# A change to a kernel

A Trainium2 kernel in raw Bass. Each change is traced through the code before it is run; then its result is given, and at the end why.

## The inputs

From the reference program:

~~~python
D_MODEL = 2048
BATCH = 1
SEQ = 256
DEPTH = 2
N_A = DEPTH // 2
N_B = DEPTH - N_A
SSM_WIDTH = D_MODEL
SSM_GROUP = 16
SSM_GROUPS = SSM_WIDTH // SSM_GROUP
SSM_STATE = 64
N_HEADS = 16
N_KV = 4
HPG = N_HEADS // N_KV
HEAD_DIM = D_MODEL // N_HEADS
ATT_WIDTH = N_HEADS * HEAD_DIM
N_BRANCH = 3
CMP_LEN = 32
CMP_STRIDE = 16
SEL_LEN = 64
SEL_TOPK = 16
WINDOW = 512
WIN_QBLOCK = 128
SEL_QCHUNK = 32
SEL_BONUS = 1e3
NEG = -1e30
EPS = 1e-6
DEPTH_2 = 1
GDN_HEADS = 8
GDN_HEAD_DIM = 128
GDN_WIDTH = GDN_HEADS * GDN_HEAD_DIM
GDN_CONV = 4
GDN_CHUNK = 64
MOBA_HEADS = 8
MOBA_HEAD_DIM = 128
MOBA_WIDTH = MOBA_HEADS * MOBA_HEAD_DIM
MOBA_BLOCK = 256
MOBA_TOPK = 3
MOBA_Q_CHUNK = 16
REL_BUCKETS = 32
REL_MAX_DIST = 2048
D_FF = ((8 * D_MODEL // 3 + 255) // 256) * 256
PROJ_SPLITS = (GDN_WIDTH,) * 4 + (GDN_HEADS,) * 2 + (MOBA_WIDTH,) * 3 + (D_MODEL,) * 2
D_PROJ = sum(PROJ_SPLITS)
RMS_EPS = 1e-6
NEG_INF = -1e30
_drawn_inputs = setup_inputs
def setup_inputs(seed=0):
    out = dict(first_inputs(seed))
    for name, value in second_inputs(seed + 1).items():
        if name != "x":
            out[name + "_2"] = value
    return out
def setup_inputs(seed=0):
    import zlib
    import numpy as np
    out = dict(_drawn_inputs(seed))
    spreads = {}
    factors = {'norm_g': 8.0,
     'mod_b': 8.0,
     'ssm_lam_re': 8.0,
     'ssm_b_glu': 8.0,
     'kv_norm_g': 8.0,
     'kv_mod_b': 8.0,
     'cmp_pe': 8.0,
     'cmp_b1': 8.0,
     'cmp_b2': 26.499,
     'q_norm_w_2': 6.084,
     'k_norm_w_2': 5.703}
    for name, (base, spread) in spreads.items():
        noise = np.random.default_rng([zlib.crc32(name.encode()), seed]).standard_normal(out[name].shape)
        drawn = base * np.exp(spread * noise) if base else spread * noise
        out[name] = __import__('jax').numpy.asarray(drawn.astype(out[name].dtype))
    for name, factor in factors.items():
        out[name] = (out[name] * factor).astype(out[name].dtype)
    return out
~~~

## The kernel

This version passes the check below. Parts that the changes do not touch are left out, as marked.

~~~python
import math
from contextlib import ExitStack
import numpy as np
import concourse.bass as bass
import concourse.mybir as mybir
F32 = mybir.dt.float32
ALU = mybir.AluOpType
ACT = mybir.ActivationFunctionType
AX_X = mybir.AxisListType.X
ds = bass.ds
P = 128
T = 256
TT = T // P
D = 2048
KD = D // P
QUARTER = KD // 4
RING = 4
SLOT_COLS = 256
SLOT = KD * SLOT_COLS
# ... lines 20 to 24 left out
GH, CH = 8, 64
# ... lines 26 to 41 left out
for _name, _n in COLS:
    COL[_name] = (sum(n for _, n in COLS[:len(COL)]), _n)
NCOLS = sum(n for _, n in COLS)
CONSTS = [("ident", 128), ("causal", 256), ("cum", 128), ("same", 128), ("decay_neg", 128),
          ("strict", 64), ("cmp_neg", 30), ("cmp_one", 30), ("iota", 256)]
CON = {}
# ... lines 48 to 64 stand in the diff
LBASE = {n: sum(c for _, c in LATE[:k]) for k, (n, _) in enumerate(LATE)}
LCOUNT = dict(LATE)
LSLOTS = sum(c for _, c in LATE)
EARLY = sum(n for _, n in ORDER)
SPLIT = {"zc": range(8), "o": range(1, 8), "ga": range(1, 8), "gb": range(4), "gb2": range(4),
         "bra": range(1, 8), "brb": (1, 2, 3, 5, 6), "out2": range(1, 8)}
SPLITS = [(n, k) for n, _ in LATE if n in SPLIT for k in SPLIT[n]]
# ... lines 72 to 75 left out
def build(nc, t):
    ctx = ExitStack()
    with ctx:
        def sb(name, shape):
            return ctx.enter_context(nc.sbuf_tensor(name, shape, F32))
        def sem(name):
            return ctx.enter_context(nc.semaphore(name))
        ring = sb("ring", [P, RING, SLOT])
        xT = sb("xT", [P, KD, T])
        hT = sb("hT", [P, KD, T])
        arena = sb("arena", [P, 6 * 4096])
# ... lines 87 to 93 left out
        w_gate = sb("w_gate", [P, KD, 48])
        w_beta = sb("w_beta", [P, KD, 16])
# ... lines 96 to 100 left out
        mod = sb("mod", [P, 128])
        gain = sb("gain", [P, KD])
        rstd = sb("rstd", [P, T])
        small = sb("small", [P, 328])
        bank = [ctx.enter_context(nc.psum_tensor(f"bank{k}", [P, 512], F32)) for k in range(RING)]
        aux = ctx.enter_context(nc.psum_tensor("aux", [P, 2048], F32))
        def B(k, lo=0, n=4096):
            return arena[:, 4096 * k + lo:4096 * k + lo + n]
        def tiles(ap):
            return ap.rearrange("p (j n) -> p j n", n=T)
        def col(name, lo=0, n=None):
            o, m = COL[name]
            return cols[:, o + lo:o + lo + (m - lo if n is None else n)]
# ... lines 114 to 116 left out
        ident = cst("ident")
        def A(k, lo=0, n=512):
            return aux[:, 512 * k + lo:512 * k + lo + n]
# ... lines 120 to 123 left out
        SH0, SC0, GT0, KSH, KSC, SH1, SC1, GT1 = (mod[:, 16 * k:16 * k + 16] for k in range(8))
        cols_in = sem("cols_in")
        x_in = sem("x_in")
        x_again = sem("x_again")
        params_in = sem("params_in")
        weights_in = [sem(f"weights_in{k}") for k in range(RING)]
        products = sem("products")
        slot_free = [sem(f"slot_free{k}") for k in range(RING)]
        acc_ready = sem("acc_ready")
        acc_used = sem("acc_used")
        c_ready = sem("c_ready")
# ... lines 135 to 141 stand in the diff
        h_ready = sem("h_ready")
        x_ready = sem("x_ready")
        stored = sem("stored")
        def wait_free(eng, n, r):
            eng.wait_ge(slot_free[n % RING], r + n // RING + 1)
        def wait_landed(eng, n, r):
            eng.wait_ge(weights_in[n % RING], 16 * r + 16 * (n // RING + 1))
        def load(sp, n, r, src):
            dst, from_ = src
            wait_free(sp, n, r)
# ... lines 152 to 159 stand in the diff
                    for x, (n, r) in enumerate(mod_slots(name, i, p)):
                        load(sp, n, r, mod_src(i, 2 * PAIRS[name] + 2 * p + x))
                for p in range(2):
                    for k in (2 * p, 2 * p + 1):
                        n, r = place(name, i, k)
                        load(sp, n, r, src(i, k))
                        if k % 2 == 0:
                            rows(p)
        def tiles_of(name, count=SLOT):
            view = t["t_" + name]
            def src(i, k):
                from_ = view[k:k + 1] if isinstance(i, int) and i == 0 else view[ds(4 * i + k, 1)]
                return (lambda slot: slot[:, 0:count]), from_.rearrange("o p n -> (o p) n")
            return src
        def steps(eng, name, body, count=None):
            count = DENSE[name] if count is None else count
            if count // 4 > 1:
                with eng.Fori(0, count // 4) as i:
                    for k in range(4):
                        body(i, k)
            else:
                for k in range(count - count % 4):
                    body(0, k)
            for k in range(count - count % 4, count):
                body(0, k)
# ... lines 185 to 190 stand in the diff
            wait_landed(pe, n, r)
            wait_free(pe, n, r)
            return n % RING
        def dense(pe, name, act, kd=KD, ready=None):
            def body(i, k):
                s = slot_ready(pe, name, i, k)
                w = ring[:, s, :].rearrange("p (j n) -> p j n", n=SLOT_COLS)
                for f in range(2):
                    for j in range(kd):
                        if ready and k == 0 and f == 0 and j % ready[2] == 0:
                            pe.wait_ge(ready[0], ready[1] + j // ready[2] + 1)
                        last = nc.tensor.matmul(bank[s][:, T * f:T * f + T], w[:, j, P * f:P * f + P], act[:, j, :],
                                                start=j == 0, stop=j == kd - 1)
                last.then_inc(products, 1)
            if name not in TURNS:
                steps(pe, name, body)
                return
            pairs = DENSE[name] // 2
            for m in range(DENSE[name]):
                body(m // 4, m % 4)
# ... lines 211 to 216 stand in the diff
            for f in range(2):
                for j in range(KD):
                    if ready and f == 0 and j % QUARTER == 0:
                        pe.wait_ge(ready[0], ready[1] + j // QUARTER + 1)
                    last = nc.tensor.matmul(bank[s][:, T * f:T * f + T], w[:, j, P * f:P * f + P], act[:, j, :],
                                            start=j == 0, stop=j == KD - 1)
            last.then_inc(products, 1)
        def dense_piece(s, act, first, count):
# ... lines 225 to 229 left out
            if first + count == 2 * KD:
                last.then_inc(products, 1)
        def dense_rows(pe, name, act):
            def body(i, k):
# ... lines 234 to 239 left out
                last.then_inc(products, 1)
# ... lines 241 to 244 left out
        def mod_pair(dve, name, i, k):
# ... lines 246 to 260 left out
            for s in (s0, s1):
                nc.vector.nop().then_inc(slot_free[s], 1)
        def mod_columns(pe, name, i, k):
            def column(x, f):
                at = 512 * MOD_BANK[name] + 4 * k + 2 * x + f
                return aux[:, slice(8 * i + at, 8 * i + at + 1) if isinstance(i, int) else ds(8 * i + at, 1)]
            pe.wait_ge(acc_ready, 2 * i + TURNS[name] + k + 1)
            for x in range(2):
                for f in range(2):
                    last = nc.tensor.matmul(column(x, f), ACC[name][:, k % 2, x, P * f:P * f + P], ones[:, 0:1],
                                            start=True, stop=True)
            last.then_inc(acc_used, 1)
# ... lines 273 to 280 left out
            nc.vector.tensor_tensor(mod[:, at:at + 16], A(MOD_BANK[name], 0, 16), col("mod_b", at, 16), ALU.add)
            dve.drain()
        def mod_rows(n, out):
            w = ring[:, n % RING, :].rearrange("p (j n) -> p j n", n=SLOT_COLS)
            for a in range(KD // 4):
                for q in range(4):
                    j = 4 * a + q
                    last = nc.tensor.matmul(out[32 * q:32 * q + 32, :], c_act[:, j:j + 1].to_broadcast([P, 32]), w[:, j, :],
                                            start=a == 0, stop=a == KD // 4 - 1)
            last.then_inc(rows_ready_m, 1)
        def mod_row_columns(stage, dst):
            for f in range(2):
                last = nc.tensor.matmul(dst[:, f:f + 1], stage[:, P * f:P * f + P], sel[:], start=True, stop=True)
            last.then_inc(cols_ready, 1)
        def product_ready(act, name, i, k):
            act.wait_ge(products, 4 * i + PBASE[name] + k + 1)
            act.wait_ge(params_in, 16 * N_PARAMS)
            n, r = place(name, i, k)
            return n % RING
        def loop_wait(act, sem, value):
            act.wait_ge(sem, value)
            act.wait_ge(params_in, 16 * N_PARAMS)
        def drain_to(act, name, dst, func=ACT.Copy, scale=1.0):
            def body(i, k):
                s = product_ready(act, name, i, k)
                at = slice(2 * k, 2 * k + 2) if isinstance(i, int) else ds(8 * i + 2 * k, 2)
                nc.scalar.activation(dst[:, at, :], bank[s][:].rearrange("p (f n) -> p f n", f=2), func,
                                     scale=scale).then_inc(slot_free[s], 1)
            steps(act, name, body)
        def wait_drained(eng, name):
            n = BASE[name] + COUNT[name] - 1
            eng.wait_ge(slot_free[n % RING], n // RING + 2)
        SQUARES = {"out": (1, B(1), None), "o": (9, B(0), B(3)), "out2": (17, B(1), None)}
        def act_mean_square(act, sq):
            act.wait_ge(x_ready, 1)
            nc.scalar.activation(sq, xT[:].rearrange("p j n -> p (j n)"), ACT.Square).then_inc(sq_ready, 1)
            act_root(act, 0)
        def act_root(act, k):
            act.wait_ge(ms_ready, k + 1)
            nc.scalar.activation(rstd[:], A(0, 0, T), ACT.Sqrt, scale=1.0 / D, bias=eps[:]).then_inc(std_ready, 1)
# ... lines 321 to 341 left out
        SUMS = {"out": 1, "o": 2, "out2": 3}
# ... lines 343 to 350 left out
        def act_residual(act, name, dst, k):
            first, sq, sq_gain = SQUARES[name]
            o = COL["final_g"][0]
            def body(i, k):
# ... lines 355 to 360 left out
                nc.scalar.activation(to, from_, ACT.Copy).then_inc(slot_free[s], 1)
# ... lines 362 to 403 left out
        GAINED = {"o": B(5), "out2": B(3)}
        gained_ready = sem("gained_ready")
        def pe_ahead(pe, name, w, out):
            x, ready = tiles(GAINED[name]), 8 * (SUMS[name] - 2)
            pe.wait_ge(gained_ready, ready + 7)
            for tiles_, f in ((range(KD - 2), 0), (range(KD - 2), 1), (range(KD - 2, KD), 0), (range(KD - 2, KD), 1)):
                if f == 0 and tiles_[0]:
                    pe.wait_ge(gained_ready, ready + 8)
# ... lines 412 to 424 left out
        def dve_scaled_rows(dve, name, r):
            x = tiles(GAINED[name])
            for q in range(4):
                at = slice(QUARTER * q, QUARTER * q + QUARTER)
                nc.vector.tensor_tensor(hT[:, at, :], x[:, at, :], rep(r, QUARTER), ALU.mult).then_inc(h_ready, 1)
            dve.drain()
        def act_late_residual(act, name, dst, k):
# ... lines 432 to 441 left out
            for s in range(LCOUNT[name]):
                if s in SPLIT[name]:
                    late_keep(act, name, s)
                else:
                    late_drain(act, name, s, two_tiles(dst, s))
# ... lines 447 to 472 left out
        def dve_rstd(dve, k):
            dve.wait_ge(std_ready, k + 1)
            nc.vector.reciprocal(rstd[:], rstd[:])
            dve.drain()
        def dve_modulated(dve, dst, g, scale, shift, r=None, signal=True):
# ... lines 478 to 480 left out
            for q in range(4):
# ... lines 482 to 490 left out
                if signal:
                    last.then_inc(h_ready, 1)
            dve.drain()
        def dve_residual(dve, name, out, gate):
            def body(i, k):
# ... lines 496 to 498 left out
                dve.wait_ge(slot_free[n % RING], r + n // RING + 2)
# ... lines 500 to 527 left out
        def wait_early(eng, s):
            eng.wait_ge(slot_free[s], len(range(s, EARLY, RING)) + 1)
# ... lines 530 to 539 left out
        def late_load(sp, name, k, count=SLOT):
            n = LBASE[name] + k
            if n < LRING:
                wait_early(sp, (EARLY + n) % RING)
            else:
                sp.wait_ge(late_done, n - LRING + 1)
            sp.dma_start(late_raw[n % LRING][:, 0:count], t["t_" + name][k]).then_inc(late_in[n % LRING], 16)
        def late_stream(sp, name, first=0, last=None):
# ... lines 548 to 556 left out
        def late_plain(pe, name, k, act, first=0, count=None, ready=None, rows=False):
# ... lines 558 to 563 left out
            for x in range(first, end):
                f, j = x // kd, x % kd
                if ready and f == 0 and j % QUARTER == 0:
                    pe.wait_ge(ready[0], ready[1] + j // QUARTER + 1)
# ... lines 568 to 591 left out
        def late_split(pe, name, k, x, t_all, halves, first=0, count=None):
# ... lines 593 to 620 left out
        def late_keep(act, name, k):
            n, m = LBASE[name] + k, SPLIT_INDEX[name, k]
            loop_wait(act, late_first, m + 1)
            nc.scalar.copy(join_keep[n % 2], late_bank(n)[0][:, 0:P]).then_inc(late_kept, 1)
        def late_drain(act, name, k, to, func=ACT.Copy, scale=1.0, rows=False):
# ... lines 626 to 629 left out
        def late_act(act, name, k, x, func):
            act.wait_ge(params_in, 16 * N_PARAMS)
# ... lines 632 to 635 left out
        def dve_sums(dve, name, k, parts=(0, 1)):
# ... lines 637 to 639 left out
            if 0 in parts:
                if m == 0:
                    wait_early(dve, (EARLY + LRING) % RING)
# ... lines 643 to 657 left out
        def dve_join(dve, name, k, to):
            v, n, m = nc.vector, LBASE[name] + k, SPLIT_INDEX[name, k]
            one, two = late_bank(n)
            dst = to.rearrange("p f n -> p (f n)")
# ... lines 662 to 703 left out
        o_halves = four(hT[:].rearrange("p j n -> p (j n)"), 8)
        _flat = w_gate[:].rearrange("p j n -> p (j n)")
        h_halves = [con[:, P:9 * P].rearrange("p (j n) -> p j n", n=P),
                    [_flat.rearrange("p (j n) -> p j n", n=P), cmp_w2[:].rearrange("p a (j n) -> p (a j) n", n=P)],
                    h_quarters[0][1],
                    E[:, 1024:2048].rearrange("p (j n) -> p j n", n=P)]
# ... lines 710 to 716 stand in the diff
                             (small[64:128, 0:64], t["log_step"][1:2, :].to_broadcast([64, 64]))):
                sp.dma_start(dst, src).then_inc(cols_in, 16)
            for dst, src in ((con[:, 0:NCON], t["con"]), (xT[:], t["xT"])):
                sp.dma_start(dst, src).then_inc(x_in, 16)
# ... lines 721 to 728 stand in the diff
                sp.dma_start(dst, src).then_inc(params_in, 16)
        def act_start(act):
            for k in range(RING):
                act.nop().then_inc(slot_free[k], 1)
            act.wait_ge(cols_in, 48)
            nc.scalar.activation(c_act[:], col("c"), ACT.Silu).then_inc(c_ready, 1)
        def dve_start(dve):
            nc.vector.memset(ones[:], 1.0)
            nc.vector.memset(eps[:], EPS)
            dve.wait_ge(x_in, 32)
# ... lines 739 to 800 stand in the diff
        dt, mag, turns, c_re, c_im = (small[:, 64 * k:64 * k + 64] for k in range(5))
        mag2 = dt
# ... lines 803 to 811 left out
        bT_kept = sem("bT_kept")
# ... lines 813 to 823 left out
        k0_ready = sem("k0_ready")
# ... lines 825 to 834 left out
        def dve_ssm_params(dve):
# ... lines 836 to 884 left out
            v.tensor_tensor(t1, t2, c_im, ALU.mult)
            v.tensor_tensor(t4, t3, c_im, ALU.mult)
            v.tensor_tensor(t5, t2, c_re, ALU.mult)
            dve.drain()
            v.tensor_tensor(t6, t0, t1, ALU.subtract)
            v.tensor_tensor(t7, t4, t5, ALU.add)
# ... lines 891 to 897 stand in the diff
                v.tensor_tensor(g(re), g(x_re), bc(a_re, 2 * CG), ALU.mult)
# ... lines 899 to 904 stand in the diff
                dve.drain()
                v.tensor_tensor(im, im, tmp, ALU.add)
# ... lines 907 to 922 stand in the diff
                    at = slice(32 * (4 * b + k), 32 * (4 * b + k) + 32)
                    last = nc.tensor.matmul(A(2 + m, 32 * b, 32)[32 * k:32 * k + 32, :], BB[2 + m][:, at], c[:, at],
                                            start=True, stop=True)
            if b == SBLOCKS - 1:
# ... lines 927 to 933 stand in the diff
            dve.drain()
            nc.vector.tensor_tensor(K0, K0, A(3), ALU.subtract)
# ... lines 936 to 940 left out
        def act_trig(act, b):
# ... lines 942 to 950 left out
            nc.scalar.activation(COS[b % 2], COS[b % 2], ACT.Copy, scale=-2.0, bias=1.0).then_inc(trig_ready, 1)
# ... lines 952 to 959 left out
        def act_ssm(act):
            def finish(b):
                act.wait_ge(ysum_ready, b + 1)
                nc.scalar.activation(u_all[:, b, :], u_all[:, b, :], ACT.Gelu_apprx_tanh).then_inc(y_kept, 1)
            for b in range(SBLOCKS):
# ... lines 965 to 968 left out
                if b % 2:
                    i, k, n, m, row, turn = z_place(b)
# ... lines 971 to 978 stand in the diff
            nc.scalar.activation(B(1), B(1), ACT.Silu).then_inc(z_kept, 1)
        def pe_ssm(pe):
# ... lines 981 to 990 left out
            def outputs(b):
# ... lines 992 to 1000 left out
                for m, (c, z, r) in enumerate(((CA_RE, zc, 0), (CA_RE, zs, 1), (CA_IM, zs, 0), (CA_IM, zc, 1))):
                    for k in range(4):
                        rows, at = slice(32 * k, 32 * k + 32), 32 * (4 * b + k)
                        nc.tensor.matmul(y[rows, 1:P], c[:, at:at + 32], z[:, k, r, 0:P - 1], start=False, stop=m == 3)
                for m, (c, z, r) in enumerate(((C_RE, zc, 0), (C_RE, zs, 1), (C_IM, zs, 0), (C_IM, zc, 1))):
                    for k in range(4):
# ... lines 1007 to 1013 stand in the diff
                    outputs(b - 1)
# ... lines 1015 to 1020 left out
                if b % 2 == 0:
                    if m:
                        old, old_turn = row_place(m - 1)
                        wait_free(pe, old + RING, old_turn)
# ... lines 1025 to 1029 left out
            wait_free(pe, row + RING, turn)
            mod_row_columns(rstd[:], z_rows[:, 256 + 14:256 + 16])
        def dve_turns(dve, b):
            dve.wait_ge(turns_ready, b + 1)
            nc.vector.tensor_scalar(ROUNDED, PH, ROUND, ROUND, ALU.add, ALU.subtract).then_inc(rounded, 1)
        def dve_ssm(dve):
# ... lines 1036 to 1040 left out
            v.nop().then_inc(bu_used, 1)
            dve_turns(dve, 1)
            for b in range(SBLOCKS):
# ... lines 1044 to 1067 left out
                v.tensor_tensor(zc[:, :, 0, :], z[:, :, 0, :], co3, ALU.mult)
                v.scalar_tensor_tensor(zc[:, :, 1, :], z[:, :, 1, :], -1.0, co3, ALU.mult, ALU.mult)
# ... lines 1070 to 1076 stand in the diff
        def pool_ssm(pool):
            g = nc.gpsimd
            def turns_of(b):
# ... lines 1080 to 1086 left out
                g.tensor_tensor(PH, PH, ROUNDED, ALU.subtract).then_inc(frac_ready, 1)
            pool.wait_ge(angle_ready, 1)
            pool.wait_ge(x_in, 32)
            pool.wait_ge(h_ready, 4)
# ... lines 1091 to 1100 left out
        def act_glu(act):
            s_all = tiles(B(2))
            def body(i, k):
# ... lines 1104 to 1110 left out
                last.then_inc(slot_free[s], 1)
            steps(act, "glu", body)
        def dve_glu(dve):
            for s in range(DENSE["glu"]):
# ... lines 1115 to 1120 left out
                dve.wait_ge(slot_free[n % RING], r + n // RING + 2)
# ... lines 1122 to 1138 left out
        vg = W[:, 1024:1536].rearrange("p (b t n) -> p b t n", b=2, t=TT)
        vcg = W[0:NCMP, 1536:1664]
# ... lines 1141 to 1147 stand in the diff
        vc_kept = sem("vc_kept")
        gates_ready = sem("gates_ready")
# ... lines 1150 to 1170 left out
        def act_kv(act):
            drain_to(act, "kv", tiles(B(4)))
            def body(i, k):
                s = product_ready(act, "kvrow", i, k)
                nc.scalar.copy(v_row[:, k // 2, :, SLOT_COLS * (k % 2):SLOT_COLS * (k % 2) + SLOT_COLS],
                               bank[s][:].rearrange("p (t n) -> p t n", t=TT)).then_inc(slot_free[s], 1)
            steps(act, "kvrow", body)
        def dve_cmp_in(dve):
            wait_drained(dve, "kv")
# ... lines 1180 to 1185 left out
        def pe_cmp(pe):
            pe.wait_ge(cmp_ready, 1)
            for k in range(2):
# ... lines 1189 to 1194 left out
                last.then_inc(products, 1)
# ... lines 1196 to 1201 left out
        def act_cmp(act):
            for k in range(2):
                s = product_ready(act, "cmp", 0, k)
                nc.scalar.activation(hid[:, k, :], bank[s][:, 0:60], ACT.Gelu_apprx_tanh,
                                     bias=col("cmp_b1", k, 1)).then_inc(hid_act, 1)
                act.wait_ge(hid_act, k + 1)
                act.nop().then_inc(slot_free[s], 1)
            act.wait_ge(cmp_out, 1)
            nc.scalar.activation(kcT, A(1, 0, 60), ACT.Identity, bias=col("cmp_b2", 0, 1)).then_inc(kc_kept, 1)
        def dve_cmp(dve):
            dve.wait_ge(cmp_out, 1)
            nc.vector.tensor_tensor(vcr.rearrange("p (h d) -> p h d", h=KV),
# ... lines 1214 to 1219 stand in the diff
                    last = nc.tensor.matmul(A(3, T, T)[32 * q:32 * q + 32, :], w_gate[:, k, first:first + 32], hT[:, k, :],
                                            start=j == 0, stop=j == KD // 2 - 1)
# ... lines 1222 to 1230 left out
        def act_gates_raw(act):
            act.wait_ge(gates_summed, 1)
            nc.scalar.copy(gate_rows, A(3, T, T)).then_inc(gates_raw, 1)
# ... lines 1234 to 1244 left out
        def dve_zc(dve):
            nc.vector.tensor_tensor(gate_fold, ident[:, 0:64], ident[:, 64:128], ALU.add).then_inc(folds_ready, 1)
# ... lines 1247 to 1270 left out
        def act_attend(act):
# ... lines 1272 to 1281 left out
            for g in range(KV):
# ... lines 1283 to 1286 left out
                nc.scalar.copy(vcg, vcr[:, ds(P * g, P)]).then_inc(group_staged, 1)
# ... lines 1288 to 1355 left out
        def dve_attend(dve):
# ... lines 1357 to 1359 left out
            v.nop().then_inc(o_used, 1)
# ... lines 1361 to 1501 left out
        def act_final0(act):
            act.wait_ge(ms2_ready, 1)
            nc.scalar.activation(rstd2, rstd2, ACT.Sqrt, scale=1.0 / D, bias=eps[:]).then_inc(std_ready, 1)
# ... lines 1505 to 1709 left out
        def sp_solve(sp):
# ... lines 1711 to 1717 left out
            src = Ls.rearrange("h c j i -> (h c) (j i)")
            for c in range(4):
                dst = arena[:, 5 * 4096:6 * 4096]
                dst = bass.AP(tensor=dst.tensor, offset=dst[c:c + 1].offset, ap=[[dst.ap[0][0] * 4, 32], [1, 4096]])
                sp.dma_start(dst, src).then_inc(L_in, 16)
# ... lines 1723 to 1755 left out
        def act_scan(act):
            def body(h):
# ... lines 1758 to 1771 left out
                for c in range(NCH):
                    r = slice(CH * (c % 2), CH * (c % 2) + CH)
                    act.wait_ge(vnew_ready, NCH * h + c + 1)
                    nc.scalar.copy(VN[r], A(2, 0, P)[r]).then_inc(vnew_kept, 1)
# ... lines 1776 to 1782 left out
                nc.scalar.copy(o_all[:, ds(h, 1), :], o_bank.rearrange("p (o n) -> p o n", o=1)).then_inc(oh_kept, 1)
# ... lines 1784 to 1837 left out
        def dve_scan(dve):
            v = nc.vector
            v.nop().then_inc(oh_kept, 1)
# ... lines 1841 to 1912 left out
        def dve_norms(dve):
# ... lines 1914 to 1922 left out
            for s in range(2):
# ... lines 1924 to 1930 left out
                v.scalar_tensor_tensor(r, r, (q_scaled, col("k_norm"))[s], aux[:], ALU.mult, ALU.mult).then_inc(norm_used, 1)
# ... lines 1932 to 1935 left out
            v.scalar_tensor_tensor(x, x, col("o_norm"), aux[:], ALU.mult, ALU.mult).then_inc(norm_used, 1)
# ... lines 1937 to 1948 left out
        rel_in = sem("rel_in")
        rel_ready = sem("rel_ready")
# ... lines 1951 to 1959 stand in the diff
            sp.wait_ge(head_done, GH + 1)
# ... lines 1961 to 1967 left out
        def sp_bias(sp):
            sp.wait_ge(rel_out, 32)
            sp.wait_ge(norm_sums, 1)
            R = t["scratch_R"]
            sp.dma_start(B(2, 3072, 2 * P), t["flips"]).then_inc(bias_in, 16)
            for f, first, n in ((0, 0, P), (1, P, T)):
                src = bass.AP(tensor=R.tensor, offset=P - P * f, ap=[[1, P], [512, GH], [1, n]])
                sp.dma_start(bias[:, :, first:first + n], src).then_inc(bias_in, 16)
# ... lines 1976 to 1981 left out
        def act_bias(act):
            act.wait_ge(rel_ready, 1)
            nc.scalar.copy(by_dist[0], A(3, 0, T)[0:GH])
            nc.scalar.copy(by_dist[1], A(3, T, T)[0:GH]).then_inc(rel_kept, 1)
        def act_qkb(act):
            act.wait_ge(conv_ready, 6)
            for name, dst in (("qb", tiles(B(0, 0, 2048))), ("kb", tiles(B(0, 2048, 2048)))):
                for s in range(LCOUNT[name]):
                    late_drain(act, name, s, two_tiles(dst, s))
            for s in range(LCOUNT["vb"]):
                if s == 3:
                    act_bias(act)
                late_drain(act, "vb", s, vb_row[:, :, SLOT_COLS * s:SLOT_COLS * s + SLOT_COLS])
# ... lines 1995 to 2004 left out
        def act_moba(act):
            for u, (g, f) in enumerate(MB):
# ... lines 2007 to 2010 left out
                nc.scalar.copy(mPT[:, 0:512 * (f + 1)], aux[:, 1024:1024 + 512 * (f + 1)]).then_inc(pT_kept, 1)
# ... lines 2012 to 2113 left out
        HALF = KD // 2
# ... lines 2115 to 2146 left out
        def sp_ffn(sp):
            def load(n, from_, half=HALF):
                sp.dma_start(ffn_slot[n % FRING][:, 0:4 * half * P], from_).then_inc(f_in[n % FRING], 16)
# ... lines 2150 to 2204 left out
        def act_keep(act, pair, firsts, done):
            loop_wait(act, f_first, firsts)
            nc.scalar.copy(f_keep[pair][:, 0:P], bank[2 * pair][:, 0:P]).then_inc(f_kept, 1)
            loop_wait(act, f_done, done)
            nc.scalar.copy(f_keep[pair][:, P:2 * P], bank[2 * pair + 1][:, 0:P]).then_inc(f_kept, 1)
# ... lines 2210 to 2306 left out
        block = ctx.enter_context(nc.Block())
        @block.sync
# ... lines 2309 to 2319 stand in the diff
            stream(sp, "kvrow", tiles_of("kvrow"))
            stream(sp, "cmp", tiles_of("cmp"))
            stream_mixed(sp, "q", tiles_of("q"), mod_tiles)
# ... lines 2323 to 2339 left out
            for q in range(4):
                at = slice(QUARTER * q, QUARTER * q + QUARTER)
                sp.wait_ge(x_ready, 1 + 3 * 8 + QUARTER // 2 * (q + 1))
                sp.dma_start(t["out"][:, at, :], xT[:, at, :]).then_inc(stored, 16)
            sp.wait_ge(stored, 16 * 4)
        @block.tensor
# ... lines 2346 to 2352 stand in the diff
            pe_residual(pe, "out", tiles(B(2)), (glu_ready, 0, 2))
            dense(pe, "kv", tiles(B(0)), ready=(h_ready, 4, QUARTER))
            dense_rows(pe, "kvrow", tiles(B(0)))
            pe_cmp(pe)
            dense(pe, "q", hT, ready=(h_ready, 8, QUARTER))
# ... lines 2358 to 2364 left out
            for s in range(LCOUNT["gdn"]):
# ... lines 2366 to 2369 left out
                if s == AHEAD - 1:
                    pe.wait_ge(h_ready, 16)
# ... lines 2372 to 2420 left out
        def _(act):
            act_start(act)
# ... lines 2423 to 2430 stand in the diff
            act_kv(act)
            act_cmp(act)
            drain_to(act, "q", q_all, ACT.Copy, SCALE)
# ... lines 2434 to 2479 left out
        def _(pool):
# ... lines 2481 to 2486 left out
        def _(dve):
            dve_start(dve)
# ... lines 2489 to 2503 stand in the diff
            dve_cmp(dve)
            dve_mods(dve, "q")
            dve_zc(dve)
            dve_attend(dve)
            nc.vector.tensor_tensor(gain[:], col("final_g"), col("mix_g"), ALU.mult)
            dve_late_residual(dve, "o", tiles(B(1)), o_halves, tiles(B(2)), GT1, gain)
# ... lines 2510 to 2561 left out
def ring_tiles(x, w_qg, w_in, kv):
    def cut(w):
        return w.reshape(-1, P, w.shape[1] // SLOT_COLS, SLOT_COLS).transpose(2, 1, 0, 3).reshape(w.shape[1] // SLOT_COLS, P, -1)
    def part(w, first, name):
        return cut(w[:, first:first + SLOT_COLS * (COUNT | LCOUNT)[name]])
    z_first = D + 48
# ... lines 2568 to 2574 stand in the diff
        "q": cut(w_qg[:, 0:D]), "zc": part(w_qg, z_first, "zc"),
        "zs": zs.reshape(2, 4, 2, P, SLOT).swapaxes(0, 1).reshape(16, P, SLOT),
        "o": cut(x["nsa_w_o"][0]), "gdn": part(w_in, 0, "gdn"), "za": part(w_in, 3072, "za"),
        "qb": part(w_in, 4112, "qb"), "kb": part(w_in, 4112 + D // 2, "kb"), "vb": part(w_in, 6160, "vb"),
        "ga": part(w_in, 7184, "ga"), "gb": part(w_in, 9232, "gb"), "gb2": part(w_in, 9232 + D // 2, "gb2"),
        "bra": cut(x["w_branch_gdn_2"][0]), "brb": cut(x["w_branch_moba_2"][0]), "out2": cut(x["w_out_2"][0]),
# ... lines 2581 to 2583 left out
def lay_out(x):
# ... lines 2585 to 2602 left out
    kv = x["w_kv"].reshape(D, 6, 512)[:, [0, 1, 2, 4, 3, 5]].reshape(D, 3072)
# ... lines 2604 to 2622 left out
    out |= {"t_" + n: w for n, w in ring_tiles(x, w_qg, w_in, kv).items()}
# ... lines 2624 to 2639 left out
~~~

## The check

Each version is built for the chip and then run in the instruction-level simulator with its race detector on. The run must end, and the outputs must be finite and agree with the reference within bounds. A version can fail by a data race, a semaphore race, a deadlock, NaN or inf, wrong values, a read of memory that it has not written, or a refusal by the build. The simulator fills memory that was never written with NaN and refuses most reads of bytes that still belong to an earlier tile.

## Change 1, to the kernel above

~~~diff
--- before.py
+++ after.py
@@ -48,17 +48,18 @@
 for _name, _n in CONSTS:
     CON[_name] = (sum(n for _, n in CONSTS[:len(CON)]), _n)
 NCON = sum(n for _, n in CONSTS)
-ORDER = [("mod0", 16), ("u", 16), ("z", 16), ("glu", 16), ("out", 16), ("kv", 16), ("kvrow", 4),
+ORDER = [("mod0", 20), ("u", 8), ("z", 16), ("glu", 16), ("out", 16), ("kv", 16), ("kvrow", 4),
          ("cmp", 2), ("q", 16)]
 BASE = {}
 for _name, _n in ORDER:
     BASE[_name] = sum(n for _, n in ORDER[:len(BASE)])
 COUNT = dict(ORDER)
 MIXED = ("u", "z", "glu", "out", "kv", "q")
-DENSE = {n: 0 if n == "mod0" else c // 2 if n in MIXED else c for n, c in ORDER}
+DENSE = {n: 0 if n == "mod0" else 8 if n == "u" else c // 2 if n in MIXED else c for n, c in ORDER}
 PBASE = {n: sum(DENSE[m] for m, _ in ORDER[:k]) for k, (n, _) in enumerate(ORDER)}
 PAIRS = {"mod0": 0} | {n: 8 + 4 * k for k, n in enumerate(MIXED)}
 ROWS = ("mod0", "z")
+MOD0 = 16
 LATE = [("zc", 8), ("zs", 16), ("o", 8), ("gdn", 12), ("za", 4), ("qb", 4), ("kb", 4), ("vb", 4),
         ("ga", 8), ("gb", 4), ("gb2", 4), ("bra", 8), ("brb", 8), ("out2", 8)]
 LRING = 3
@@ -135,7 +136,6 @@
         sel_ready = sem("sel_ready")
         rows_ready_m = sem("rows_ready_m")
         cols_ready = sem("cols_ready")
-        mod_ready = sem("mod_ready")
         sq_ready = sem("sq_ready")
         ms_ready = sem("ms_ready")
         std_ready = sem("std_ready")
@@ -152,8 +152,39 @@
             sp.dma_start(dst(ring[:, n % RING, :]), from_).then_inc(weights_in[n % RING], 16)
         def stream(sp, name, src):
             steps(sp, name, lambda i, k: load(sp, BASE[name] + k, i, src(i, k)), COUNT[name])
-        def stream_mod0(sp, src):
-            steps(sp, "mod0", lambda i, k: load(sp, BASE["mod0"] + k, i, src(i, k)), COUNT["mod0"])
+        def mod0_slot(m):
+            q, x = m // QUARTER, m % QUARTER
+            return 5 * q + x, 8 * (x // 2) + 2 * q + x % 2
+        def whole(name, k):
+            return (lambda slot: slot[:, 0:SLOT]), t["t_" + name][k]
+        def stream_mod0(sp):
+            for q in range(4):
+                for m in range(QUARTER * q, QUARTER * q + QUARTER):
+                    n, tile = mod0_slot(m)
+                    load(sp, n, 0, whole("mod", tile))
+                load(sp, 5 * q + 4, 0, whole("uk", q))
+        U_ROOMS = [arena[:, 4096:8192], xT[:].rearrange("p j n -> p (j n)")]
+        u_in = [sem(f"u_in{q}") for q in range(2)]
+        u_drained = sem("u_drained")
+        def sp_u_rest(sp):
+            def dense_load(m):
+                if m == 0:
+                    sp.wait_ge(k0_ready, 1)
+                elif m == 1:
+                    sp.wait_ge(h_ready, 4)
+                else:
+                    sp.wait_ge(products, 4 + m - 1)
+                sp.dma_start(U_ROOMS[m % 2], t["t_u"][m]).then_inc(u_in[m % 2], 16)
+            def pair_load(p):
+                for x, (n, r) in enumerate(mod_slots("u", p // 2, p % 2)):
+                    load(sp, n, r, whole("mod", 2 * PAIRS["u"] + 2 * p + x))
+            dense_load(0)
+            pair_load(0)
+            dense_load(1)
+            pair_load(1)
+            for p in (2, 3):
+                dense_load(p)
+                pair_load(p)
         def stream_mixed(sp, name, src, mod_src):
             with sp.Fori(0, COUNT[name] // 8) as i:
                 def rows(p):
@@ -185,6 +216,8 @@
         def place(name, i, k):
             return (BASE[name] + 4 * (k // 2) + 3 * (k % 2), 2 * i) if name in MIXED else (BASE[name] + k, i)
         def mod_slots(name, i, k):
+            if name == "u":
+                return [(BASE[name] + 2 * k + x, i) for x in range(2)]
             return [(BASE[name] + 4 * k + (2 - x if name == "q" else 1 + x), 2 * i) for x in range(2)]
         def slot_ready(pe, name, i, k):
             n, r = place(name, i, k)
@@ -211,6 +244,40 @@
                 if m % 2 == 0 and m:
                     mod_columns(pe, name, (m // 2 - 1) // 2, (m // 2 - 1) % 2)
             mod_columns(pe, name, (pairs - 1) // 2, (pairs - 1) % 2)
+        def pe_u_slice(pe, q):
+            n = 5 * q + 4
+            wait_landed(pe, n, 0)
+            pe.wait_ge(h_ready, q + 1)
+            w = ring[:, n % RING, :].rearrange("p (j n) -> p j n", j=QUARTER)
+            for o in range(8):
+                for j in range(QUARTER):
+                    last = nc.tensor.matmul(bank[o // 2][:, T * (o % 2):T * (o % 2) + T], w[:, j, P * o:P * o + P],
+                                            hT[:, QUARTER * q + j, :], start=q == 0 and j == 0 and o % 2 == 0,
+                                            stop=q == 3 and j == QUARTER - 1 and o % 2 == 1)
+                if q == 3 and o % 2:
+                    last.then_inc(products, 1)
+                if q in TURNED:
+                    pe_transposed(pe, 8 * TURNED.index(q) + o)
+            pe.nop().then_inc(slot_free[n % RING], 1)
+        def pe_u_rest(pe):
+            for m in range(4):
+                pe.wait_ge(u_in[m % 2], 16 * (m // 2 + 1))
+                pe.wait_ge(u_drained, m + 1)
+                w = U_ROOMS[m % 2].rearrange("p (j n) -> p j n", n=SLOT_COLS)
+                for f in range(2):
+                    for j in range(KD):
+                        last = nc.tensor.matmul(bank[m][:, T * f:T * f + T], w[:, j, P * f:P * f + P], hT[:, j, :],
+                                                start=j == 0, stop=j == KD - 1)
+                last.then_inc(products, 1)
+                if m:
+                    mod_columns(pe, "u", (m - 1) // 2, (m - 1) % 2)
+            mod_columns(pe, "u", 1, 1)
+        def act_u(act, first):
+            for m in range(first, first + 4):
+                act.wait_ge(products, m + 1)
+                act.wait_ge(params_in, 16 * N_PARAMS)
+                nc.scalar.activation(u_all[:, 2 * m:2 * m + 2, :], bank[m % 4][:].rearrange("p (f n) -> p f n", f=2),
+                                     ACT.Copy).then_inc(u_drained, 1)
         def dense_slot(pe, name, i, k, act, ready=None):
             s = slot_ready(pe, name, i, k)
             w = ring[:, s, :].rearrange("p (j n) -> p j n", n=SLOT_COLS)
@@ -710,7 +777,7 @@
         bra_halves = four(hT[:].rearrange("p j n -> p (j n)")[:, 0:2048], 4)
         brb_halves = four(hT[:].rearrange("p j n -> p (j n)")[:, 2048:4096], 4)
         ZC_H, O_H, H_H, H_H3, BRA_H, BRB_H, OUT2_H = range(1, 8)
-        N_PARAMS = 5
+        N_PARAMS = 4
         def sp_start(sp):
             for dst, src in ((cols[:], t["cols"]),
                              (small[0:64, 0:64], t["log_step"][0:1, :].to_broadcast([64, 64])),
@@ -721,8 +788,7 @@
             for dst, name in ((RAW_RE, "b_re"), (RAW_IM, "b_im"), (C_RE, "ssm_c_re"), (C_IM, "ssm_c_im")):
                 sp.dma_start(dst, t[name]).then_inc(ssm_in, 16)
         def sp_params(sp):
-            for dst, src in ((w_gate[:].rearrange("p j n -> p (j n)"), t["w_gate"]),
-                             (w_beta[:].rearrange("p j n -> p (j n)"), t["w_beta"]),
+            for dst, src in ((w_beta[:].rearrange("p j n -> p (j n)"), t["w_beta"]),
                              (cmp_w2[:], t["cmp_w2"].rearrange("k a b -> a k b")),
                              (cmp_b2r, t["cmp_b2v"].to_broadcast([NCMP, P])),
                              (gdn_rows[:], t["gdn_rows"].to_broadcast([P, 16]))):
@@ -739,62 +805,61 @@
             nc.vector.reduce_sum(sel[:], ident.rearrange("p (a b) -> p a b", b=32)[:, :, 0], AX_X).then_inc(sel_ready, 1)
             dve.drain().then_inc(x_ready, 1)
         ROW_STAGE = [W[:, SLOT_COLS * k:SLOT_COLS * k + SLOT_COLS] for k in range(2)]
-        FIRST_TURNED = 8
+        TURNED = (1, 2)
+        MOD_ROWS = A(1, T, T)
         def pe_mod0(pe):
             pe.nop().then_inc(acc_used, 2)
             pe.wait_ge(c_ready, 1)
             pe.wait_ge(sel_ready, 1)
-            for n in range(COUNT["mod0"]):
-                if n > 1:
-                    wait_free(pe, n + RING - 2, 0)
-                wait_landed(pe, n, 0)
-                mod_rows(n, bank[n % 2][:, 0:SLOT_COLS])
-                if n:
-                    wait_free(pe, n + RING - 1, 0)
-                    mod_row_columns(ROW_STAGE[(n - 1) % 2], A(1, 2 * n - 2, 2))
-                if n >= FIRST_TURNED:
-                    for b in range(2):
-                        pe_transposed(pe, 2 * (n - FIRST_TURNED) + b)
-            wait_free(pe, n + RING, 0)
-            mod_row_columns(ROW_STAGE[n % 2], A(1, 2 * n, 2))
+            def columns(m):
+                n, tile = mod0_slot(m)
+                wait_free(pe, n + RING, 0)
+                mod_row_columns(ROW_STAGE[m % 2], A(1, 2 * tile, 2))
+            for q in range(4):
+                for m in range(QUARTER * q, QUARTER * q + QUARTER):
+                    n, _ = mod0_slot(m)
+                    wait_landed(pe, n, 0)
+                    mod_rows(n, MOD_ROWS)
+                    columns(m)
+                pe_u_slice(pe, q)
             pe.wait_ge(bT_kept, SBLOCKS)
         def act_mod0(act):
-            for n in range(COUNT["mod0"]):
-                if n > 1:
-                    act.wait_ge(cols_ready, n - 1)
-                act.wait_ge(rows_ready_m, n + 1)
-                nc.scalar.copy(ROW_STAGE[n % 2], bank[n % 2][:, 0:SLOT_COLS]).then_inc(slot_free[n % RING], 1)
-                if n >= FIRST_TURNED:
-                    for b in range(2):
-                        act_transposed(act, 2 * (n - FIRST_TURNED) + b)
-        def dve_mod0_bias(dve):
-            dve.wait_ge(cols_ready, COUNT["mod0"])
-            nc.vector.tensor_tensor(mod[:, 0:32], A(1, 0, 32), col("mod_b", 0, 32), ALU.add)
-            dve.drain()
-        def dve_norm0(dve):
-            nc.vector.scalar_tensor_tensor(gain[:], SC0, 1.0, col("norm_g", 0, 16), ALU.add, ALU.mult)
+            for q in range(4):
+                for m in range(QUARTER * q, QUARTER * q + QUARTER):
+                    if m > 1:
+                        act.wait_ge(cols_ready, m - 1)
+                    act.wait_ge(rows_ready_m, m + 1)
+                    nc.scalar.copy(ROW_STAGE[m % 2], MOD_ROWS).then_inc(slot_free[mod0_slot(m)[0] % RING], 1)
+                if q in TURNED:
+                    for b in range(8):
+                        act_transposed(act, 8 * TURNED.index(q) + b)
+        def dve_norm0(dve, q):
+            first = QUARTER * q
+            at = slice(first, first + QUARTER)
+            dve.wait_ge(cols_ready, QUARTER * q + QUARTER)
+            nc.vector.tensor_tensor(SH0[:, at], A(1, first, QUARTER), col("mod_b", first, QUARTER), ALU.add)
+            nc.vector.tensor_tensor(SC0[:, at], A(1, 16 + first, QUARTER), col("mod_b", 16 + first, QUARTER), ALU.add)
+            dve.drain()
+            nc.vector.scalar_tensor_tensor(gain[:, at], SC0[:, at], 1.0, col("norm_g", first, QUARTER), ALU.add, ALU.mult)
             x4 = xT[:].rearrange("p j (c s) -> p j s c", s=2)
             h4 = hT[:].rearrange("p j (s c) -> p j s c", s=2)
             r4 = rstd[:].rearrange("p (o c s) -> p o s c", o=1, s=2).to_broadcast([P, QUARTER, 2, P])
-            for q in range(4):
-                at = slice(QUARTER * q, QUARTER * q + QUARTER)
-                nc.vector.tensor_tensor(h4[:, at], x4[:, at], r4, ALU.mult)
-                dve.drain()
-                for j in range(QUARTER * q, QUARTER * q + QUARTER):
-                    last = nc.vector.tensor_scalar(hT[:, j, :], hT[:, j, :], gain[:, j:j + 1], SH0[:, j:j + 1],
-                                                   ALU.mult, ALU.add)
-                last.then_inc(h_ready, 1)
+            nc.vector.tensor_tensor(h4[:, at], x4[:, at], r4, ALU.mult)
+            dve.drain()
+            for j in range(first, first + QUARTER):
+                last = nc.vector.tensor_scalar(hT[:, j, :], hT[:, j, :], gain[:, j:j + 1], SH0[:, j:j + 1],
+                                               ALU.mult, ALU.add)
+            last.then_inc(h_ready, 1)
             dve.drain()
         u_all, z_all = tiles(B(0)), tiles(B(1))
-        hflat = hT[:].rearrange("p j n -> p (j n)")
         xflat = xT[:].rearrange("p j n -> p (j n)")
-        RAW_RE, RAW_IM = hflat[:, 0:2048], hflat[:, 2048:4096]
+        RAW_RE, RAW_IM = B(3, 0, 2048), B(3, 2048, 2048)
         BB = [arena[:, 2048 * k:2048 * k + 2048] for k in range(4)]
         BT = arena[:, 2 * 4096:4 * 4096].rearrange("p (b n) -> p b n", n=512)
         C_RE, C_IM, CA_RE, CA_IM = (arena[:, 4 * 4096 + 2048 * k:4 * 4096 + 2048 * k + 2048] for k in range(4))
         Z = [xflat[:, 1024 * k:1024 * k + 1024] for k in range(2)]
         MS, ZC = xflat[:, 2048:3072], xflat[:, 3072:4096]
-        ROUNDED = MS[:, 0:512]
+        ROUNDED = w_gate[:].rearrange("p j n -> p (j n)")[:, 0:512]
         ZS, K0, PH = E[:, 0:1024], E[:, 1024:1536], E[:, 1536:2048]
         NSIN = [W[:, 1024 * k:1024 * k + 512] for k in range(2)]
         COS = [W[:, 1024 * k + 512:1024 * k + 1024] for k in range(2)]
@@ -891,7 +956,7 @@
             dve.drain()
         def dve_ssm_matrices(dve):
             v = nc.vector
-            def scaled(re, im, x_re, x_im, a_re, a_im):
+            def scaled(re, im, x_re, x_im, a_re, a_im, between=None):
                 def g(x):
                     return x.rearrange("p (a n) -> p a n", n=2 * CG)
                 tmp = E[:]
@@ -899,6 +964,8 @@
                 v.tensor_tensor(g(tmp), g(x_im), bc(a_im, 2 * CG), ALU.mult)
                 v.tensor_tensor(g(im), g(x_im), bc(a_re, 2 * CG), ALU.mult)
                 dve.drain()
+                if between:
+                    between()
                 v.tensor_tensor(re, re, tmp, ALU.subtract)
                 dve.drain()
                 v.tensor_tensor(g(tmp), g(x_re), bc(a_im, 2 * CG), ALU.mult)
@@ -907,16 +974,17 @@
                 dve.drain()
             dve.wait_ge(ssm_in, 64)
             scaled(BB[0], BB[1], RAW_RE, RAW_IM, t6, t7)
-            scaled(BB[2], BB[3], RAW_RE, RAW_IM, c_re, c_im)
+            dve_rstd(dve, 0)
+            scaled(BB[2], BB[3], RAW_RE, RAW_IM, c_re, c_im, lambda: dve_norm0(dve, 0))
             v.nop().then_inc(bb_ready, 1)
             scaled(CA_RE, CA_IM, C_RE, C_IM, t3, t2)
         def pe_transposed(pe, b):
             pe.wait_ge(bb_ready, 1)
-            if b > 1:
-                pe.wait_ge(bT_kept, b - 1)
+            if b:
+                pe.wait_ge(bT_kept, b)
             at = slice(P * b, P * b + P)
             for m in range(4):
-                last = nc.tensor.transpose(bank[2 + b % 2][:, P * m:P * m + P], BB[m][:, at], ident)
+                last = nc.tensor.transpose(A(0, P * m, P), BB[m][:, at], ident)
             last.then_inc(bT_ready, 1)
             for m, c in ((0, C_RE), (1, C_IM)):
                 for k in range(4):
@@ -927,7 +995,7 @@
                 last.then_inc(k0_ready, 1)
         def act_transposed(act, b):
             act.wait_ge(bT_ready, b + 1)
-            nc.scalar.copy(BT[:, b, :], bank[2 + b % 2][:]).then_inc(bT_kept, 1)
+            nc.scalar.copy(BT[:, b, :], A(0)).then_inc(bT_kept, 1)
         def dve_k0(dve):
             dve.wait_ge(k0_ready, 1)
             nc.vector.tensor_copy(K0, A(2))
@@ -971,8 +1039,8 @@
                     s = product_ready(act, "z", i, k)
                     nc.scalar.copy(z_all[:, 2 * m:2 * m + 2, :],
                                    bank[s][:].rearrange("p (f n) -> p f n", f=2)).then_inc(slot_free[s], 1)
-                    act.wait_ge(rows_ready_m, COUNT["mod0"] + m + 1)
-                    act.wait_ge(cols_ready, COUNT["mod0"] + m)
+                    act.wait_ge(rows_ready_m, MOD0 + m + 1)
+                    act.wait_ge(cols_ready, MOD0 + m)
                     nc.scalar.copy(rstd[:], z_rows[:, 0:SLOT_COLS]).then_inc(slot_free[row % RING], 1)
             finish(SBLOCKS - 1)
             act.drain()
@@ -1007,7 +1075,7 @@
                         rows, at = slice(32 * k, 32 * k + 32), 32 * (4 * b + k)
                         last = nc.tensor.matmul(y[rows, P:2 * P], c[:, at:at + 32], z[:, k, r, :], start=m == 0, stop=m == 3)
                 last.then_inc(y_ready, 1)
-            wait_drained(pe, "u")
+            pe.wait_ge(u_drained, 8)
             inputs(0)
             for b in range(SBLOCKS):
                 if b:
@@ -1070,7 +1138,7 @@
                 dve.drain().then_inc(turned, 1)
             finish(SBLOCKS - 1)
         def dve_z_bias(dve):
-            dve.wait_ge(cols_ready, COUNT["mod0"] + 8)
+            dve.wait_ge(cols_ready, MOD0 + 8)
             at = 4 * PAIRS["z"]
             nc.vector.tensor_tensor(mod[:, at:at + 16], z_rows[:, 256:272], col("mod_b", at, 16), ALU.add)
             dve.drain()
@@ -1141,7 +1209,6 @@
         SS, PP, PT = B(5, 1024, 1024), B(5, 2048, 1024), B(5, 3072, 1024)
         mx, rc = small[:, 96:100], small[:, 100:104]
         cmp_ready = sem("cmp_ready")
-        hid_ready = sem("hid_ready")
         hid_act = sem("hid_act")
         cmp_out = sem("cmp_out")
         kc_kept = sem("kc_kept")
@@ -1214,6 +1281,7 @@
                                     A(2)[0:NCMP].rearrange("p (h d) -> p h d", h=KV),
                                     rep(cmp_b2r, KV), ALU.add).then_inc(vc_kept, 1)
         def pe_gates(pe):
+            pe.wait_ge(x_again, 32)
             for j in range(KD // 2):
                 for q in range(4):
                     k, first = j + KD // 2 * (q // 2), 16 * (q % 2)
@@ -1951,9 +2019,7 @@
         rel_kept = sem("rel_kept")
         rel_out = sem("rel_out")
         bias_in = sem("bias_in")
-        bias_ready = sem("bias_ready")
         qkb_ready = sem("qkb_ready")
-        yb_ready = sem("yb_ready")
         mix_ready = sem("mix_ready")
         mSS, mPP, mPT = W[:, 0:1024], W[:, 1024:2048], E[:, 0:1024]
         def sp_rel(sp):
@@ -2309,11 +2375,13 @@
         def _(sp):
             sp_start(sp)
             mod_tiles = tiles_of("mod")
-            stream_mod0(sp, mod_tiles)
+            stream_mod0(sp)
+            sp_u_rest(sp)
             sp_params(sp)
-            for name in ("u", "z", "glu"):
+            for name in ("z", "glu"):
                 stream_mixed(sp, name, tiles_of(name), mod_tiles)
             sp.wait_ge(y_kept, SBLOCKS)
+            sp.dma_start(w_gate[:].rearrange("p j n -> p (j n)"), t["w_gate"]).then_inc(x_again, 16)
             sp.dma_start(xT[:], t["xT"]).then_inc(x_again, 16)
             for name in ("out", "kv"):
                 stream_mixed(sp, name, tiles_of(name), mod_tiles)
@@ -2346,7 +2414,7 @@
         def _(pe):
             pe_mean_square(pe, B(2))
             pe_mod0(pe)
-            dense(pe, "u", hT, ready=(h_ready, 0, QUARTER))
+            pe_u_rest(pe)
             pe_ssm(pe)
             pe.wait_ge(y_kept, SBLOCKS)
             dense(pe, "glu", u_all)
@@ -2423,8 +2491,9 @@
             act_ssm_params(act)
             act_mean_square(act, B(2))
             act_mod0(act)
+            act_u(act, 0)
             act_trig(act, 0)
-            drain_to(act, "u", u_all)
+            act_u(act, 4)
             act_ssm(act)
             act_glu(act)
             act_residual(act, "out", tiles(B(3)), 1)
@@ -2489,15 +2558,15 @@
             dve_ssm_params(dve)
             dve.wait_ge(c_ready, 1)
             dve_ssm_matrices(dve)
-            dve_rstd(dve, 0)
+            for q in (1, 2):
+                dve_norm0(dve, q)
             dve_k0(dve)
-            dve_mod0_bias(dve)
-            dve_norm0(dve)
+            dve_norm0(dve, 3)
             dve_turns(dve, 0)
             dve_mods(dve, "u")
             dve_ssm(dve)
             dve_glu(dve)
-            dve.wait_ge(x_again, 16)
+            dve.wait_ge(x_again, 32)
             dve_residual(dve, "out", tiles(B(3)), GT0)
             dve_norm1(dve)
             dve_cmp_in(dve)
@@ -2568,7 +2637,8 @@
     zs = cut(w_qg[:, z_first + D:z_first + 3 * D])
     return {
         "mod": cut(np.concatenate([x["mod_w"][0], x["kv_mod_w"], x["mod_w"][1]], 1)),
-        "u": cut(x["ssm_w_in"][0][:, 0:D]), "z": cut(x["ssm_w_in"][0][:, D:2 * D]),
+        "uk": x["ssm_w_in"][0][:, 0:D // 2].reshape(4, 4, P, D // 2).transpose(0, 2, 1, 3).reshape(4, P, -1),
+        "u": cut(x["ssm_w_in"][0][:, D // 2:D]), "z": cut(x["ssm_w_in"][0][:, D:2 * D]),
         "glu": cut(x["ssm_w_glu"][0]), "out": cut(x["ssm_w_out"][0]),
         "kv": cut(kv[:, 0:D]), "kvrow": part(kv, D, "kvrow"),
         "cmp": x["cmp_w1"].reshape(2, CMP_LEN, P, P).transpose(0, 2, 1, 3).reshape(2, P, -1),
~~~

### Trace

1. The diff, hunk by hunk.
- ORDER: mod0 16→20, u 16→8; DENSE["u"] is kept at 8; MOD0=16. BASE and EARLY follow.
- `mod_ready` removed.
- `mod0_slot`, `U_ROOMS` (B(1) and xT), `u_in`, `u_drained` and `sp_u_rest` added; `stream_mod0` reworked.
- `mod_slots` gets a "u" case.
- `pe_u_slice`, `pe_u_rest` and `act_u` added: bank[0..3], `products`, `slot_free`.
- N_PARAMS 5→4; the w_gate load leaves `sp_params`.
- `pe_mod0`, `act_mod0` and `dve_norm0` reworked: MOD_ROWS=A(1,256,256); RAW moves from hT to B(3); ROUNDED moves to w_gate.
- `scaled` gets `between`; transposes go to A(0), one at a time.
- z waits use MOD0; `pe_ssm` waits `u_drained` 8.
- Three unused-looking semaphores removed; `pe_gates` waits `x_again` 32.
- SP, PE, ACT and DVE sequences reordered; host tensors `uk` and `u` cut.

2. Ring numbering. mod0 now takes n=0..19, so BASE["u"]=20, BASE["z"]=28. Slot 0 is used by n=0,4,8,12,16: five frees plus the initial nop give 6. The load n=20, r=0 waits for 20//4+1=6. With r=1 it waits for 7. z's n=28 waits for 8, and two u pair uses bring the count to 8. `wait_landed` for n=20 is 96, the sixth DMA on that slot. EARLY shrinks by 4, so residues stay. Closes.

3. Mod columns. For q=0, x=0..3 the tiles are 0,1,8,9, landing at A(1) columns 0-3 and 16-19. `dve_norm0(0)` reads A(1,0,4) and A(1,16,4). For q=3 the tiles are 6,7,14,15, columns 12-15 and 28-31. They match `first` and `16 + first`.

4. Could DVE read aux bank 1 while PE writes MOD_ROWS there? `dve_norm0(q)` waits `cols_ready` 4q+4, and PE's next instruction group is `pe_u_slice`, which waits `h_ready` q+1. That increment follows the DVE read. ACT's last row copy precedes the last columns, through `wait_free(pe, n + RING, 0)`. Closes.

5. Accumulation across slices. `start=q == 0 and j == 0 and o % 2 == 0` marks only the first matmul of each bank. The odd o has no start and finds cleared bits, so it overwrites at q=0 and adds later. The Trainium skill's PSUM page gives this as a legal idiom for groups on disjoint columns. Transposes go to A(0) and K0 to A(2), A(3), so they do not clear bank[0..3]. Closes.

6. Transposes. `pe_transposed(b)` waits `bT_kept` ≥ b; ACT copies b after `bT_ready` b+1. q=1 covers b=0..7 and q=2 covers 8..15. `bb_ready` comes after both `scaled` calls on BB, and RAW in B(3) is last read before it, so BT may overwrite B(3). The `between` call runs with tmp=E live; `dve_norm0` writes mod, gain and hT only. Closes.

7. Slice slot release. `pe.nop().then_inc(slot_free[n % RING], 1)` follows the matmuls of the slice. For n=4 it brings slot_free[0] to 3, which admits the load n=8 into ring slot 0. Does that nop show that the last matmul has read the slot? The PSUM page says an increment on a trailing nop may fire while the matmul is in flight. For q=0 no wait on the last matmul stands between. This is a possible data race at the ring slot. Whether the detector models the nop so is not settled by the printed lines.

8. Rooms. Room 0 is B(1)=BB[2], BB[3]; `k0_ready` follows the last K0 matmul and all transposes. Room 1 is xT; `h_ready` 4 follows the last norm read. Reuse waits: m=2 waits `products` 5 and m=3 waits `products` 6, each the product of the tile that used the room. The data ordering is right.

9. Who meets `products` 5? Slice q=3 increments it for o=1,3,5,7, giving 4. The fifth comes from `pe_u_rest` m=0, which waits `u_in[0]` 16 and `u_drained` ≥ 1. `u_drained` is incremented only in `act_u`. The first trip there is m=0:
`act.wait_ge(products, 1)`, satisfied;
`act.wait_ge(params_in, 16 * N_PARAMS)`, which is 64.

10. Who brings `params_in` to 64? The increment printed is in `sp_params`: `sp.dma_start(dst, src).then_inc(params_in, 16)`, four DMAs. The SP block runs `stream_mod0(sp)`, `sp_u_rest(sp)`, `sp_params(sp)` in that order. Can SP leave `sp_u_rest` earlier? Its trips: dense_load(0) waits `k0_ready`, met; pair_load(0) fills n=20,21; dense_load(1) waits `h_ready` 4, met; pair_load(1) fills n=22,23; then dense_load(2) executes `sp.wait_ge(products, 4 + m - 1)`, that is 5.

11. The circle follows. SP waits for products 5. PE m=0 must produce it and waits for u_drained 1. ACT must produce that and waits for params_in 64. SP would produce it only after the blocked wait. ACT's `act_start`, `act_mean_square` and `act_mod0` add nothing to `params_in`, and SP cannot pass its wait. Before the change, `sp_params` came directly after `stream_mod0`, ahead of every dense u load, and so the same wait in `product_ready` could be met.

12. Does something else stop earlier? Mod0 progress: load n=4 needs the ACT copy of m=0; n=8 needs slice 0; slice 0 needs `h_ready` 1, from ssm_in, rstd and cols_ready 4, all available. DVE does norm0(1), norm0(2), k0, norm0(3); PE needs `h_ready` 2, 3, 4 in that order, and k0 comes after slice 2. No earlier circle.

13. Remaining places. w_gate is loaded after `y_kept` and read after `x_again` 32, both DMAs counted; ROUNDED, written by DVE, is used before that as far as printed. The `uk` reshape gives [q][p][j][n], 4×1024 columns, matching `rearrange(... j=QUARTER)`. `u` holds the upper half in 4 tiles, matching u_all rows 8-15 through act_u m=4..7. The mod tiles are 16..23. These close.

14. Weighing. The slice nop is a possible race that is met earlier in time, but the detector's treatment of it is open. The circle SP → PE → ACT → SP on `products`, `u_drained` and `params_in` holds on every schedule. The forecast is a hang in the u projection.

Verdict before the run: it deadlocks (chance of passing: 3 in 100).

### Result

The version failed with a data race.

~~~text
RaceCondition: Single-core race (core 0)
WRITE(ring) without proper synchronization with prior op READ(ring) which is PE instruction #89, but this WRITE is only synchronized with PE instructions through #88. The current op is SDMA packets on HWDGE queue of SP (qSPDynamicHW) engines 0,1,2,3,4,5,6,7,8,9,10,11,12,13,14,15 (#17 on engine 0).
Prior Instruction I-1008 :  PE Matmult wait:S[h_ready]>=1 out=[dt.float32@bank0_set:[[512, 128], [1, 256]]] in=[dt.float32@hT_set:[[4096, 128], [1, 256]], dt.float32@ring_set:[[16384, 128], [1, 128]]] start_tensor_calc=True stop_tensor_calc=False tile_size=(128, 128) tile_position=(0, 0) 
Current Instruction I-78 :  SP DMACopy wait:S[slot_free0]>=3 out=[dt.float32@ring_set:[[16384, 128], [1, 4096]]] in=[dt.float32@in_t_mod_set+5767168:[[4096, 128], [1, 4096]]] queue=qSPDynamicHW mode=Copy oob_is_err=True cce_op=AluOpType.bypass single_packet=False ant_dge_precooked=True  update:S[weights_in0]+=16
~~~

## Trying a fix

Step 7 found it: SP's load I-78, waiting `slot_free0>=3`, is synchronized only through PE #88, while slice 0's Matmult #89 reads that ring slot; the trailing nop vouches for none of slice 0's matmuls. The circle of steps 9 to 11 stands behind it, so `sp_params` must precede `sp_u_rest`.

~~~diff
--- before.py
+++ after.py
@@ -257,7 +257,11 @@
                 if q == 3 and o % 2:
                     last.then_inc(products, 1)
+                if q < 3 and o == 7:
+                    last.then_inc(slot_free[n % RING], 1)
                 if q in TURNED:
                     pe_transposed(pe, 8 * TURNED.index(q) + o)
-            pe.nop().then_inc(slot_free[n % RING], 1)
+            if q == 3:
+                pe.wait_ge(products, 4)
+                pe.nop().then_inc(slot_free[n % RING], 1)
         def pe_u_rest(pe):
             for m in range(4):
@@ -2377,6 +2381,6 @@
             mod_tiles = tiles_of("mod")
             stream_mod0(sp)
+            sp_params(sp)
             sp_u_rest(sp)
-            sp_params(sp)
             for name in ("z", "glu"):
                 stream_mixed(sp, name, tiles_of(name), mod_tiles)
~~~

Slices 0 to 2 now free their slot on their last matmul. Slice 3's last matmul already raises `products`, so its nop waits for count 4, a wait on a completed matmul. Each slice still adds one free, so the ring counts hold. The four parameter DMAs no longer depend on product 5. Left-out parts, such as `dve_mods` for u and the pool code around xT, remain the risk. Chance of passing: 77 in 100.

The patched version passed the check.

The check accepts the two hunks together. It does not test the `sp_params` move alone, and the patched version was not run on a chip. The patch cures the race and keeps the change. After slice 3, PE now also waits for its own `products` 4 before going on. The cause's "`sp_params` must precede `sp_u_rest`" is too strong: issuing the DMAs before the wait of `dense_load(2)` would also break the circle.

## Why change 1 failed

The Trainium skill's PSUM page decides the case: a nop runs on the sequencer once earlier work is dispatched, not completed, so its increment is no completion signal. A chip is exposed to weights overwritten under a running slice.

Before the change, ACT freed these slots with its copy, after a wait that the tile's last matmul satisfied through `rows_ready_m` or `products`.

The circle has its own rule: the DMAs that meet a wait have to be issued before their queue blocks on work behind that wait.

The trace in hindsight. Step 7 had the pair and the deciding rule, then left it open with "Whether the detector models the nop so is not settled by the printed lines." Step 14 let that doubt rank the race below the hang, although the page calls such an increment unsafe and the check runs a race detector. The race lies in slice 0, while the circle closes only after slice 3, when SP waits for `products` 5, so the race is met first.

Steps 9 to 11 hold by the printed order of calls. The failing run stopped before that circle, so no run showed the hang. The patched version does not have it, since `sp_params(sp)` now precedes `sp_u_rest(sp)`.

To carry over. When a change frees a buffer that matmuls read, check that the increment sits on the last matmul, on a later matmul or on a drain, or follows a wait that shows the last matmul complete. A trailing PE nop with no such wait is a race, unless the engine that refills the buffer is ordered after the last matmul in another way. Such a race is met before a hang that starts later.
